# A change to a kernel

A Trainium2 kernel in raw Bass. Each change is traced through the code before it is run; then its result is given, and at the end why.

## The inputs

From the reference program:

~~~python
D_MODEL = 1024
BATCH = 1
SEQ = 128
DEPTH = 2
DEC_BATCH = 1
DEC_SEQ = 256
PAST_LEN = 128
GRID_W = 64
N_MIX = (DEPTH + 1) // 2
N_CONV = DEPTH // 2
MLA_HEADS = 8
MLA_NOPE = 64
MLA_ROPE = 32
MLA_V = 64
Q_LORA = 384
KV_LORA = 256
ROPE_BASE = 10000.0
Q_BLOCK = 128
RET_HEADS = 8
RET_DK = 64
RET_DV = 64
RET_CHUNK = 128
EVEN_SPLITS = (Q_LORA, KV_LORA, MLA_ROPE, RET_HEADS * RET_DK, RET_HEADS * RET_DK,
               RET_HEADS * RET_DV, RET_HEADS * RET_DV)
IN_EVEN = sum(EVEN_SPLITS)
MIX_WIDTH = MLA_HEADS * MLA_V + RET_HEADS * RET_DV
CONV_W = 3
D_FF = 2816
N_EXPERTS = 8
TOP_K = 2
D_FF_EXPERT = 2816
ALPHA = (2.0 * DEPTH) ** 0.25
BETA = (8.0 * DEPTH) ** -0.25
kernel_name = 'hybrid_mla_retention_shortconv_diffusion_step'
~~~

The reference program's inputs, by name, type and shape:

~~~text
x_prompt: float32 [1, 128, 1024]
x_sample: float32 [1, 256, 1024]
c: float32 [1, 1024]
cache_ckv: float32 [1, 1, 128, 256]
cache_kpe: float32 [1, 1, 128, 32]
state_ret_fwd: float32 [1, 1, 8, 64, 64]
state_ret_bwd: float32 [1, 1, 8, 64, 64]
c_ctx: float32 [1024]
w_mod: float32 [2, 1024, 6144]
b_mod: float32 [2, 6144]
ln_g: float32 [2, 2, 1024]
ln_b: float32 [2, 2, 1024]
w_in_mix: float32 [1, 1024, 2720]
q_a_gain: float32 [1, 384]
kv_a_gain: float32 [1, 256]
w_q_b: float32 [1, 384, 768]
w_kv_b: float32 [1, 256, 1024]
ret_decay_fwd: float32 [1, 8]
ret_decay_bwd: float32 [1, 8]
w_out_mix: float32 [1, 1024, 1024]
w_in_conv: float32 [1, 1024, 3072]
conv_w: float32 [1, 3, 1024]
w_out_conv: float32 [1, 1024, 1024]
ffn_gate: float32 [1, 1024, 2816]
ffn_up: float32 [1, 1024, 2816]
ffn_down: float32 [1, 2816, 1024]
router_w: float32 [1, 1024, 8]
router_b: float32 [1, 8]
exp_gate: float32 [1, 8, 1024, 2816]
exp_up: float32 [1, 8, 1024, 2816]
exp_down: float32 [1, 8, 2816, 1024]
~~~

## The kernel

This version passes the check below. Parts that the changes do not touch are left out, as marked.

~~~python
from contextlib import ExitStack
import numpy as np
import concourse.bass as bass
from concourse import mybir
from concourse.bass import ds
F32 = mybir.dt.float32
F32R = mybir.dt.float32r
I32 = mybir.dt.int32
ALU = mybir.AluOpType
ACT = mybir.ActivationFunctionType
AX = mybir.AxisListType.X
P = 128
D = 1024
KD = D // P
TILES = 3
T_ALL = TILES * P
# ... lines 17 to 25 left out
ATT_SCALE = float(NOPE + ROPE) ** -0.5
RET_SCALE = float(DV) ** -0.5
# ... lines 28 to 30 left out
C_RK, C_RV, C_RG = C_RQ + HD, C_RQ + 2 * HD, C_RQ + 3 * HD
# ... lines 32 to 34 left out
RAW = 3
# ... lines 36 to 42 left out
CHUNK_PAIRS = [(0, 1), (2, 3), (4, 5), (6, 7), (8, 9), (10,)]
# ... lines 44 to 51 left out
MOD_CHUNKS = [(layer, v, h) for layer in (0, 1) for v in range(6) for h in (0, 1)]
# ... lines 53 to 62 left out
MOD_LAST = [22, 23]
MOD_COLUMNS = [15, 10, 11] + list(MOD_IN_CONV.values())
MOD_ORDER = (MOD_FIRST + MOD_IN_PROJ + MOD_AFTER_PROJ + MOD_MID + MOD_COLUMNS)
GATES = (4, 5, 10, 11, 16, 17)
MOD_POSTS = [sum(2 if MOD_CHUNKS[g][1] % 3 == 2 else 1 for g in MOD_ORDER[:i]) for i in range(len(MOD_ORDER) + 1)]
# ... lines 68 to 95 left out
STREAM, AT = _stream()
U_MOE = len(STREAM)
# ... lines 98 to 101 left out
def expert_unit(u):
# ... lines 103 to 117 left out
R_COND, R_QG, R_CONVW, R_BMOD = 0, 16, 19, 43
# ... lines 119 to 160 left out
def weight_unit(w, n, expert=None):
    def halves(mat, c0, width, k0, nk):
        half = (nk + 1) // 2
        src = mat.rearrange("(k p) n -> p k n", p=P)
        return [(b - a, src[:, k0 + a:k0 + b, c0:c0 + width]) for a, b in ((0, half), (half, nk))]
# ... lines 166 to 168 left out
    def ffn(gate, up, down, i):
        for phase in (0, 1):
            pairs, downs = PHASE_PAIRS[phase], PHASE_DOWN[phase]
            if i < 2 * len(pairs):
                chunk = CHUNK_PAIRS[PHASE_CHUNKS[phase][i // 4]]
                c, k0 = chunk[0] * PAIR, 4 * (i % 2)
                if len(chunk) == 2:
                    return halves((gate, up)[i % 4 // 2], c, WIDE, k0, 4)
                return [(4, m.rearrange("(k p) n -> p k n", p=P)[:, k0:k0 + 4, c:c + PAIR]) for m in (gate, up)]
            i -= 2 * len(pairs)
            if i < len(downs):
                return rows(down, 2 * pairs[0] + 2 * i)
            i -= len(downs)
# ... lines 182 to 207 left out
def build(nc, t, outs):
    ctx = ExitStack()
    with ctx:
        sems = {}
        def sem(name):
            if name not in sems:
                sems[name] = ctx.enter_context(nc.semaphore(name))
            return sems[name]
        KB = 1024
# ... lines 217 to 236 left out
        R_H, R_G, R_P, R_Y = region(24 * KB), region(24 * KB), region(36 * KB), region(12 * KB)
        R_S = region(9 * KB)
# ... lines 239 to 259 left out
        ident = cst("ident")
# ... lines 261 to 271 left out
        H_tok = [place(f"H_{x}", [P, TILES, D], F32R, R_H, o * KB) for x, o in (("hi", 0), ("lo", 12))]
# ... lines 273 to 294 left out
        gT = [place(f"gT_{x}", [P, KD, T_ALL], F32R, R_G, o * KB) for x, o in (("hi", 0), ("lo", 12))]
# ... lines 296 to 308 left out
        hfT = place("hfT", [P, KD, T_ALL], F32, R_P, 0)
# ... lines 310 to 316 left out
        g_rows = place("g_rows", [P, D], F32, R_S, 4608)
        g_rows_more = place("g_rows_more", [P, D], F32, R_P, 14 * KB)
        h_full = place("h_full", [P, TILES, D], F32, R_P, 0)
# ... lines 320 to 345 left out
        ps = ctx.enter_context(nc.psum_tensor("ps", [P, 8, 512], F32))
# ... lines 347 to 374 left out
                self.behind = [eng.alloc_register(f"{name}_{what}") for what in ("tiles", "parts", "halves")]
# ... lines 376 to 415 left out
        class Weights:
            def __init__(self, pe, n, e=None):
                pe.wait_ge(sem("w_ready"), val(2 * n + 2, 2 * FFN_UNITS, e))
                self.hi, self.lo = w_hi[:, n % SPLIT, :], w_lo[:, n % SPLIT, :]
            def used(self, ins):
                ins.then_inc(sem("w_used"), 1)
# ... lines 422 to 442 left out
        def _(sp):
            def load(n, e=None):
                for (nk, src), (part, cols) in zip(weight_unit(t, n, e), enumerate(unit_parts(n))):
# ... lines 446 to 448 left out
                    dst = raw[:, n % RAW, cols].rearrange("p (k n) -> p k n", k=nk)
# ... lines 450 to 484 left out
            for i in range(TILES):
                sp.wait_ge(sem(f"y_ready{i}"), 1)
                dst = outs[0][0] if i == 0 else outs[1][0, (i - 1) * P:i * P, :]
# ... lines 488 to 572 left out
                    pool.wait_ge(sem("post_done"), MOD_POSTS[GATE_PLACE[k] + 2])
# ... lines 574 to 585 left out
        def _(pe):
# ... lines 587 to 593 left out
                        pe.wait_ge(sem("post_done"), MOD_POSTS[place_])
# ... lines 595 to 606 left out
                        pe.wait_ge(sem("post_done"), MOD_POSTS[place_])
# ... lines 608 to 616 left out
            def mod_post(g, conds=(0, 1)):
                place_ = MOD_ORDER.index(g)
                pe.wait_ge(sem("m4_ready"), place_ + 1)
                posts = MOD_POSTS[place_]
                if posts >= 1:
                    pe.wait_ge(sem("post_done"), posts)
                if g in GATES:
                    pe.wait_ge(sem("selrow_ready"), 1)
                    pe.wait_ge(sem("m4_lo"), GATES.index(g) + 1)
                    hi, lo = gate_parts(g)
                    for cond in (0, 1):
                        mm(ps[:, 7 - cond, :], selrow[:, cond, :], hi, start=True, stop=False)
                        mm(ps[:, 7 - cond, :], selrow[:, cond, :], lo, start=False,
                           stop=True).then_inc(sem("post_ready"), 1)
                elif MOD_CHUNKS[g][1] % 3 == 2:
                    for cond in conds:
                        if cond:
                            pe.wait_ge(sem("post_done"), posts + 1)
                        mm(ps[:, 7, :], selrow[:, cond, :].bitcast(F32), mod_sums(g),
                           start=True, stop=True).then_inc(sem("post_ready"), 1)
                else:
                    for k in range(4):
                        last = mm(ps[:, 7, 2 * k:2 * k + 2], mod_sums(g)[:, k * P:(k + 1) * P], cst("selcol"),
                                  start=True, stop=True)
                    last.then_inc(sem("post_ready"), 1)
# ... lines 642 to 649 left out
            def turn_x(k, tiles=range(TILES)):
                for i in tiles:
                    if k:
                        pe.wait_ge(sem("x_ready"), TILES * (k - 1) + i + 1)
                    for half in (0, 1):
                        for j in range(4):
                            kc = 4 * half + j
                            last = nc.tensor.transpose(ps[:, 2 * i + half, j * P:(j + 1) * P],
                                                       X[:, i, kc * P:(kc + 1) * P], ident)
                        last.then_inc(sem("xT_ready"), 1)
# ... lines 660 to 664 left out
            pe.wait_ge(sem("rows_in"), 16 * 6)
# ... lines 666 to 702 left out
            pe.wait_ge(sem("post_done"), MOD_POSTS[MOD_ORDER.index(MOD_AFTER_MLA[0])])
# ... lines 704 to 808 left out
                        pe.wait_ge(sem("post_done"), MOD_POSTS[MOD_ORDER.index(MOD_AFTER_MLA[0]) + 1])
# ... lines 810 to 942 left out
            pe.wait_ge(sem("post_done"), MOD_POSTS[MOD_ORDER.index(MOD_COLUMNS[0])])
            turn_mix(range(4))
            def down(src, widths, unit, acc, tiles, first, last_phase, ready, e=None, by_tile=False, between=lambda: None,
# ... lines 946 to 978 left out
                both = [None, None]
# ... lines 980 to 1008 left out
            for _ in down(mixT, [2] * 4, lambda j: U_OUT0 + j, all_banks, TILES, True, True, ready_mix, by_tile=True,
                          between=lambda: turn_x(1, (0,))):
                pass
            turn_x(1, (1,))
            def ffn(src, unit, tiles, e, before_unit=lambda u: None, before_tile=lambda u, i: None,
                    after_unit=lambda u: None, after_phase=lambda phase: None, between=lambda: None):
# ... lines 1015 to 1017 left out
                single = tiles == 1
                acc = (lambda i, half: 2 + half) if single else all_banks
                def turn_prod(c):
# ... lines 1021 to 1023 left out
                    if e is None and c == PHASE_PAIRS[1][0]:
                        pe.wait_ge(sem("post_done"), MOD_POSTS[MOD_ORDER.index(MOD_IN_CONV[2])])
                    if pairs0 + prev >= 0 and prev >= 0:
                        pe.wait_ge(sem("pT_lo"), val(pairs0 + prev + 1, per, e))
                    for i in range(tiles):
# ... lines 1029 to 1031 left out
                        for j in (0, 1):
                            last = nc.tensor.transpose(ps[:, b, o + j * P:o + j * P + rows],
                                                       prod[i][0:rows, cols + j * P:cols + (j + 1) * P], ident[0:rows, 0:rows])
                    last.then_inc(sem("pT_turned"), 1)
                u = 0
                for phase in (0, 1):
                    pairs = PHASE_PAIRS[phase]
                    waiting = []
                    for c in PHASE_CHUNKS[phase]:
                        wide = len(CHUNK_PAIRS[c]) == 2
                        if c > PHASE_CHUNKS[phase][0]:
                            pe.wait_ge(sem("sg_ready"), val(chunks0 + c, per_chunk, e))
                        def halves(w, q, i):
                            half, b = q % 2, q // 2 * tiles + i
                            for k in range(4):
                                out = ps[:, b, :] if wide else ps[:, b, :].rearrange("p (s n) -> p s n", s=2)
                                ws = [x[:, k * WIDE:(k + 1) * WIDE] if wide else
                                      x.rearrange("p (s k n) -> p k s n", s=2, k=4)[:, k] for x in (w.hi, w.lo)]
                                group = half == 0 and k == 0, half == 1 and k == 3
                                if i and second_is_half(tiles, e):
                                    last = product_halves(out, src[0][:, 4 * half + k, i * P:(i + 1) * P], ws, *group)
                                else:
                                    last = product3(out, [x[:, 4 * half + k, i * P:(i + 1) * P] for x in src], ws, *group)
                            return last
                        first_two = e is None and c == 0
                        if first_two:
                            both = [None, None]
                            for i in range(tiles):
                                for q in (0, 1):
                                    if i == 0:
                                        both[q] = Weights(pe, unit(q), e)
                                    before_tile(q, i)
                                    last = halves(both[q], q, i)
                                    if i == tiles - 1:
                                        both[q].used(last)
                            u = 2
                        for q in range(2 if first_two else 0, 4 if wide else 2):
                            before_unit(u)
                            w = Weights(pe, unit(u), e)
                            for i in range(tiles):
                                last = halves(w, q, i)
                            w.used(last)
                            if waiting:
                                turn_prod(waiting.pop(0))
                            after_unit(u)
                            u += 1
                        waiting = list(CHUNK_PAIRS[c])
                    if not single and phase == 0:
# ... lines 1080 to 1085 left out
                    for d_ in down(prodT, PHASE_DOWN[phase], lambda j, u=u: unit(u + j), acc, tiles, phase == 0 or not single,
                                   phase == 1 or not single, ready, e, by_tile=e is None and phase == 1,
                                   between=between, second_banks=None if single else last_products,
# ... lines 1089 to 1091 left out
                        after_unit(u + d_)
                        before_unit(u + d_ + 1)
                    u += len(PHASE_DOWN[phase])
                    after_phase(phase)
# ... lines 1096 to 1115 left out
            ffn(hT, dense_unit, TILES, None, dense_mods, dense_input, after_phase=dense_phase,
                between=lambda: turn_x(2, (0,)))
            turn_x(2, (1,))
            both = [None, None]
# ... lines 1120 to 1142 left out
            for n in range(2, 12):
                f, third = n // 3, n % 3
                w = Weights(pe, AT["conv", (f, third)])
                for j in (0, 1):
                    if f == 1 and third:
                        pe.wait_ge(sem((None, "by_ready", "z_ready")[third]), j + 1)
                    elif f >= 2:
                        done = 2 * (f - 2) if third == 0 else 2 * (f - 1)
                        pe.wait_ge(sem(("conv_c_in", "z_ready", "by_ready")[third]), done + j + 1)
                    elif f == 0:
                        pe.wait_ge(sem("z_tok_ready"), 2)
                    bank = 2 * third + j if f else 2 + j
                    for k in range(KD):
                        cols = slice(k * 256 + j * P, k * 256 + (j + 1) * P)
                        last = product3(ps[:, bank, 0:T_ALL], (w.hi[:, cols], w.lo[:, cols]),
# ... lines 1158 to 1162 left out
                w.used(last)
                if n in MOD_CONV_POST:
                    mod_post(MOD_CONV_POST[n])
                if n in MOD_IN_CONV:
                    column_products(MOD_IN_CONV[n])
            def ready_conv(k):
                if k == 0:
                    pe.wait_ge(sem("by_lo"), KD)
# ... lines 1171 to 1193 stand in the diff
                mm(ps[:, 6, lag * N_EXP:TILES * N_EXP], rank_tab[:, 1 if lag else 0, :],
                   rt[:, 0, 0:TILES - lag, :], start=lag == 0, stop=lag == TILES - 1)
# ... lines 1196 to 1205 stand in the diff
                    cols = slice(half * 512, half * 512 + 512)
                    for x in (0, 1):
                        for i in range(TILES):
                            last = mm(ps[:, bank + half, :], sel[:, i, :], H_tok[x][:, i, cols],
                                      start=x + i == 0, stop=x == 1 and i == TILES - 1)
                    last.then_inc(sem("g_out"), 1)
            def next_rows(g, bank):
                pe.wait_ge(sem("sel_ready"), g + 1)
                for i in range(TILES):
                    last = mm(ps[:, bank, 0:1], sel[:, i, :].bitcast(F32), cst("token")[:, i:i + 1],
                              start=i == 0, stop=i == TILES - 1)
                last.then_inc(sem("g_out"), 2)
            def turn_rows(g, bank, rows):
                for half in (0, 1):
                    pe.wait_ge(sem("g_in"), g * 2 + 2)
                    for k in range(4):
                        kc = 4 * half + k
                        last = nc.tensor.transpose(ps[:, bank + half, k * P:(k + 1) * P],
# ... lines 1224 to 1235 stand in the diff
                pe.wait_ge(sem("g_lo"), tiles0 * 2 + 2)
                if tiles > 1:
                    if e:
                        pe.wait_ge(sem("y_staged"), tiles0)
                    for s in range(1, tiles):
                        g = tiles0 + s
                        gather(g, bank)
                        turn_rows(g, bank, g_rows_more)
                        pe.wait_ge(sem("g_hi"), g * 2 + 2)
                        pe.wait_ge(sem("g_lo"), g * 2 + 2)
                def between(u):
                    if u == COUNT_AT:
                        route.load(e + 1)
                    if tiles == 2 and u == SECOND_PHASE + 1:
                        pe.wait_ge(sem("y_part"), parts0 + tiles)
                    if e and tiles == 1 and u == 2:
                        pe.wait_ge(sem("y_staged"), tiles0)
                    elif e == N_EXP - 1:
                        pass
                    elif u == (GATHER_AT if tiles == 3 else GATHER_AT - 2):
                        if tiles == 3:
                            pe.wait_ge(sem("pT_lo"), val(PAIRS + PAIRS, PAIRS, e))
                        next_rows(tiles0 + tiles, bank)
                    elif u == GATHER_AT + 2:
                        pe.wait_ge(sem("rows_landed"), 16 * (e + 1))
                        turn_rows(tiles0 + tiles, bank, g_rows)
                def sums_out(phase):
                    if tiles == 1:
                        return
                    if phase == 0:
                        pe.wait_ge(sem("y_part"), parts0 + (1 if tiles == 2 else tiles))
                    else:
                        pe.wait_ge(sem("y_staged"), tiles0 + 1)
                ffn(gT, expert_unit, tiles, e, after_unit=between, after_phase=sums_out)
            for e in range(N_EXP):
                route.by_tiles(e, expert)
        @block.scalar
        def _(act):
            split = splitter(lambda n: act_split(act, n))
            step = [0]
# ... lines 1276 to 1279 left out
            def mod_copy(g):
                act.wait_ge(sem("w_used"), AT["mod", g] + 2)
                dst = gate_parts(g)[0] if g in GATES else mod_sums(g)
                nc.scalar.copy(dst, ps[:, 6, :]).then_inc(sem("m4_ready"), 1)
            def column_copy(g):
                act.wait_ge(sem("column_used"), 2 * column_unit(g, 1) + 2)
                dst = gate_parts(g)[0] if g in GATES else mod_sums(g)
                nc.scalar.copy(dst, ps[:, 6, :]).then_inc(sem("m4_ready"), 1)
            def modulations(chunks):
                for g in chunks:
# ... lines 1290 to 1297 stand in the diff
                    act.wait_ge(sem("xT_ready"), done + 1)
                    if dst is None:
                        if n >= 2:
                            act.wait_ge(sem("hT_ready"), done - 1)
                        out = hf[:, n % 2, :, :]
                    else:
                        out = dst[:, 4 * half:4 * half + 4, cols]
                    cond = min(i, 1)
                    for j in range(4):
                        k = 4 * half + j
                        last = nc.scalar.activation(out[:, j, :], ps[:, n, j * P:(j + 1) * P], ACT.Identity,
                                                    bias=mod_col[:, shift, k, cond:cond + 1],
                                                    scale=mod_col[:, scale, k, cond:cond + 1])
                    last.then_inc(sem("hf_ready"), 1)
                    if dst is None:
                        act.wait_ge(sem("hf_ready"), done + 1)
                        nc.scalar.copy(hT[0][:, 4 * half:4 * half + 4, cols], out).then_inc(sem("hT_hi"), 1)
                    if n == 1:
                        after_first()
            act.wait_ge(sem("cond_turned"), 1)
            chain(nc.scalar.activation(cond_f[:, :], ps[:, 0, 0:16], ACT.Silu))
            nc.scalar.copy(cond_hi[:, :], cond_f[:, :]).then_inc(sem("cond_hi"), 1)
            act.wait_ge(sem("cols_ready"), 1)
            nc.scalar.copy(cols1[:, :], ps[:, 1, 96:208]).then_inc(sem("cols_done"), 1)
            nc.scalar.copy(cols0[:, 0:91], ps[:, 1, 0:91]).then_inc(sem("cols_done"), 1)
            modulations(MOD_FIRST)
            act.wait_ge(sem("post_done"), MOD_POSTS[len(MOD_FIRST)])
            modulate(0, 0, 1)
            act.wait_ge(sem("const_in"), 16)
            nc.scalar.copy(selrow[:, :, :], cst("selrow").rearrange("p (c n) -> p c n", c=2)).then_inc(sem("selrow_ready"), 1)
            for c, (c0, width) in enumerate(PROJ_CHUNKS[:2]):
# ... lines 1329 to 1333 left out
                nc.scalar.copy(proj[:, :, c0:c0 + width], ps[:, c * 3:c * 3 + 3, 0:width]).then_inc(sem("proj_in"), 1)
# ... lines 1335 to 1349 left out
            for m in range(KKV + KQ):
                act.wait_ge(sem("lat_turned"), m + 1)
                b = 6 + m % 2
                if m < KKV:
                    nc.scalar.copy(ckvT[0][:, m, :], ps[:, b, :]).then_inc(sem("lat_hi"), 1)
                else:
                    k = m - KKV
                    nc.scalar.activation(qnT[0][:, k, :], ps[:, b, 0:T_ALL], ACT.Copy,
                                         scale=cols0[:, R_QG + k:R_QG + k + 1]).then_inc(sem("lat_hi"), 1)
            act.wait_ge(sem("lat_turned"), 6)
            nc.scalar.copy(kpeT[0][:, :], ps[:, 7, :]).then_inc(sem("lat_hi"), 1)
            split(U_KV)
            for m in range(15):
# ... lines 1363 to 1372 left out
                if m < 2:
                    nc.scalar.copy(V01[:, m, :], ps[:, b, :]).then_inc(sem("mla_in"), 1)
                elif m < 4:
                    nc.scalar.copy(V23[:, m - 2, :], ps[:, b, :]).then_inc(sem("mla_in"), 1)
                elif m < 8:
                    nc.scalar.copy(kNT[0][:, m - 4, :], ps[:, b, :]).then_inc(sem("mla_in"), 1)
                elif m < 11:
                    nc.scalar.copy(qR[:, m - 8, :], ps[:, b, 0:HEADS * ROPE]).then_inc(sem("mla_in"), 1)
                else:
                    nc.scalar.copy(qNT[0][:, m - 11, :], ps[:, b, 0:T_ALL]).then_inc(sem("mla_in"), 1)
            for k in range(2):
                act.wait_ge(sem("qR_turned"), k + 1)
                nc.scalar.copy(qRT[0][:, k, :], ps[:, 3 + k, 0:T_ALL]).then_inc(sem("qRT_hi"), 1)
            modulations(MOD_AFTER_MLA)
            def ret_proj_in(m):
# ... lines 1388 to 1396 left out
                nc.scalar.activation(proj[:, i, c0:c0 + HD], ps[:, i, :], ACT.Silu if c0 == C_RG else ACT.Copy,
                                     scale=RET_SCALE if c0 == C_RK else 1.0).then_inc(sem("ret_proj_in"), 1)
            for m in range(TILES * HEADS):
# ... lines 1400 to 1406 left out
                nc.scalar.activation(E[:, m % 2, 0:w_], ps[:, 3 + m % 2, 0:w_], ACT.Exp, bias=mx[:, m % 2, 1:2],
                                     scale=ATT_SCALE, accum_out=den[:, i, h:h + 1]).then_inc(sem("e_ready"), 1)
# ... lines 1409 to 1429 left out
            def mask_exps(heads):
                for m in heads:
                    nc.scalar.activation(mask[:, m, :], lags[:, 0, :], ACT.Exp, scale=lg[:, m:m + 1])
                    nc.scalar.activation(mask_b[:, m, :], lags[:, 1, :], ACT.Exp, scale=lg[:, 8 + m:9 + m]).then_inc(sem("mask_exp"), 1)
# ... lines 1434 to 1447 left out
            nc.scalar.copy(s_ctx[:, :, :], ps[:, 2, :].rearrange("p (h v) -> p h v", h=HEADS)).then_inc(sem("sctx_ready"), 1)
# ... lines 1449 to 1451 left out
            for i in range(TILES):
                act.wait_ge(sem("ret_out"), i + 1)
                nc.scalar.copy(mix[1][:, i, :], ps[:, 3 + i, :]).then_inc(sem("ret_in"), 1)
            def mix_hi(chunks):
                for k in chunks:
                    act.wait_ge(sem("mix_turned"), k + 1)
                    nc.scalar.copy(mixT[0][:, k, :], ps[:, 6 + k % 2, 0:T_ALL]).then_inc(sem("mixT_hi"), 1)
# ... lines 1459 to 1467 left out
            def ffn(unit, tiles, e, splits, after_phase, halves0=None):
# ... lines 1469 to 1482 left out
                for phase in (0, 1):
                    waiting = []
                    for c in PHASE_CHUNKS[phase]:
                        wide = len(CHUNK_PAIRS[c]) == 2
                        for q in range(4 if wide else 2):
# ... lines 1488 to 1492 left out
                            if q == 1:
                                act.wait_ge(sem("w_used"), val(unit(u - 1) + 1, FFN_UNITS, e))
# ... lines 1495 to 1520 left out
            modulate(2, 4, 5, after_first=lambda: split(AT["conv", (0, 1)], 0))
            split(AT["conv", (0, 0)])
            for i in range(TILES):
# ... lines 1524 to 1527 left out
                nc.scalar.copy(c_tok[:, i, :], ps[:, 2 * i, 0:2 * P]).then_inc(sem("c_tok_in"), 1)
            for n in range(12):
                f, third = n // 3, n % 3
                unit = AT["conv", (f, third)]
                split(unit)
                for j in (0, 1):
                    if third == 0 and f:
                        if j == 0:
                            act.wait_ge(sem("conv_out"), n - 1)
                        else:
                            act.wait_ge(sem("w_used"), unit + 1)
                        act.wait_ge(sem("z_ready"), 2 * (f - 1) + j + 1)
                        nc.scalar.copy(conv_c[:, j, :], ps[:, j, 0:T_ALL]).then_inc(sem("conv_c_in"), 1)
                    elif third == 2:
                        act.wait_ge(sem("by_ready"), 2 * f + j + 1)
# ... lines 1543 to 1561 stand in the diff
            nc.scalar.activation(small[:, 8:8 + TILES], small[:, 0:TILES], ACT.Exp).then_inc(sem("gate_exp"), 1)
            def rows_in(g, bank, rows):
                for half in (0, 1):
                    act.wait_ge(sem("g_out"), g * 2 + (half + 1))
                    nc.scalar.copy(rows[:, 512 * half:512 * half + 512], ps[:, bank + half, :]).then_inc(sem("g_in"), 1)
            def gathered_hi(g, bank, s, n=P):
                for half in (0, 1):
                    act.wait_ge(sem("g_turned"), g * 2 + (half + 1))
                    nc.scalar.copy(gT[0][:, 4 * half:4 * half + 4, s * P:s * P + n],
# ... lines 1571 to 1576 stand in the diff
            route = Routed(act, mybir.EngineType.Activation, "act")
            def expert(tiles, e, tiles0, parts0, halves0):
                bank = 6 if tiles == 3 else 4
                if tiles > 1:
                    for s in range(1, tiles):
                        g = tiles0 + s
                        rows_in(g, bank, g_rows_more)
                        gathered_hi(g, bank, s, HALF if second_is_half(tiles, e) else P)
                def splits(u):
# ... lines 1586 to 1588 left out
                    if u == GATHER_AT + 3 and e < N_EXP - 1:
                        gathered_hi(tiles0 + tiles, bank, 0)
                def stage(phase, u):
                    if tiles == 1 and phase == 0:
                        return
                    if e and (tiles == 1 or phase == 0):
                        act.wait_ge(sem("y_landed"), tiles0 * 16)
                    if tiles == 1 or phase == 0:
                        act.wait_ge(sem("w_used"), val(expert_unit(u), FFN_UNITS, e))
                    for s in range(tiles):
                        out = Y[:, s, :].rearrange("p (a n) -> p a n", a=2)
                        if phase == 0:
                            nc.scalar.copy(out, ps[:, 2 * s:2 * s + 2, :]).then_inc(sem("y_part"), 1)
                            continue
                        if tiles == 1:
                            nc.scalar.copy(out, ps[:, 2:4, :]).then_inc(sem("y_staged"), 1)
                        act.wait_ge(sem("y_staged"), tiles0 + (s + 1))
# ... lines 1606 to 1614 left out
            for i in range(TILES):
                act.wait_ge(sem(f"y_in{i}"), 32)
                nc.scalar.activation(Y[:, i, :], Y[:, i, :], ACT.Copy, scale=wt[:, 0, i:i + 1]).then_inc(sem("y_weighted"), 1)
        @block.vector
        def _(dve):
# ... lines 1620 to 1628 left out
            def gate_lo(g):
                if g not in low_part_done:
                    hi, lo = gate_parts(g)
                    dve.wait_ge(sem("m4_ready"), MOD_ORDER.index(g) + 1)
                    tt(lo, ps[:, 6, :], hi.bitcast(F32), ALU.subtract).then_inc(sem("m4_lo"), 1)
                    low_part_done.add(g)
            def mod_out(g, conds=(0, 1)):
                layer, v, half = MOD_CHUNKS[g]
                posts = MOD_POSTS[MOD_ORDER.index(g)]
                if v % 3 == 2:
                    if g in GATES:
                        gate_lo(g)
                    if half == 0:
                        dve.wait_ge(sem("gbias_in"), 16 * (2 * layer + v // 3 + 1))
                    for cond in conds:
                        dve.wait_ge(sem("post_ready"), posts + cond + 1)
                        cols = slice(half * 512, half * 512 + 512)
                        bias = gate_bias_mid if g in MOD_MID else gate_bias_last if g in MOD_LAST else gate_bias
                        bank = 7 - cond if g in GATES else 7
                        tt(gate_bc[:, cond, cols], ps[:, bank, :], bias[:, cols], ALU.add).then_inc(sem("post_done"), 1)
                else:
                    dve.wait_ge(sem("post_ready"), posts + 1)
                    bcol = (cols0[:, R_BMOD:R_BMOD + 48] if layer == 0 else cols1[:, 0:48])
                    b = bcol[:, v * KD + 4 * half:v * KD + 4 * half + 4].unsqueeze(2).broadcast_to([P, 4, 2])
                    src = ps[:, 7, 0:8].rearrange("p (k c) -> p k c", c=2)
                    slot = 4 * layer + 2 * (v // 3) + v % 3
                    stt(mod_col[:, slot, 4 * half:4 * half + 4, :], src, float(v % 3), b, ALU.add, ALU.add).then_inc(sem("post_done"), 1)
# ... lines 1656 to 1665 left out
            def fold(k, posts):
                shift, scale = mod_col[:, 2 * (k + 1), :, :], mod_col[:, 2 * (k + 1) + 1, :, :]
                g, b = (cols1[:, 48 + 32 * v + 8 * k:56 + 32 * v + 8 * k].unsqueeze(2).broadcast_to([P, KD, 2]) for v in (0, 1))
                dve.wait_ge(sem("post_done"), posts)
# ... lines 1670 to 1672 left out
                tt(scale, scale, g, ALU.mult).then_inc(sem("folded"), 1)
            def full_rows(k, i):
                rows = ln_rows if k < 2 else ln_rows_late
                dve.wait_ge(sem("xT_ready"), 2 * TILES * (k + 2))
                dve.wait_ge(sem("ln_rows_in"), 32 * (k + 1))
                tt(X[:, i, :], X[:, i, :], rows[:, 0, :], ALU.mult).then_inc(sem("x_scaled"), 1)
                dve.wait_ge(sem("x_scaled"), TILES * k + i + 1)
                tt(X[:, i, :], X[:, i, :], rows[:, 1, :], ALU.add).then_inc(sem("x_full"), 1)
            def input_lo(norm, i):
                for half in (0, 1):
                    n = 2 * i + half
                    part = (slice(None), slice(4 * half, 4 * half + 4), slice(i * P, (i + 1) * P))
                    dve.wait_ge(sem("hT_hi"), 2 * TILES * norm + n + 1)
                    tt(hT[1][part], hf[:, n % 2, :, :], hT[0][part].bitcast(F32), ALU.subtract).then_inc(sem("hT_ready"), 1)
            def layer_norm(k, summed, ready):
                halves = lambda ap: ap.rearrange("p (a n) -> p a n", a=2)
# ... lines 1689 to 1703 left out
                def normalise(i):
# ... lines 1705 to 1711 left out
                    ts(X[:, i, :], X[:, i, :], mv[:, i, 0:1], mv[:, i, 3:4], ALU.subtract, ALU.mult).then_inc(sem("x_ready"), 1)
# ... lines 1713 to 1794 left out
            for m in range(KKV + KQ):
                dve.wait_ge(sem("lat_hi"), m + 1)
                b = 6 + m % 2
                if m < KKV:
                    tt(ckvT[1][:, m, :], ps[:, b, :], ckvT[0][:, m, :].bitcast(F32), ALU.subtract).then_inc(sem("lat_lo"), 1)
                else:
                    k = m - KKV
                    stt(qnT[1][:, k, :], ps[:, b, 0:T_ALL], cols0[:, R_QG + k:R_QG + k + 1],
                        qnT[0][:, k, :].bitcast(F32), ALU.mult, ALU.subtract).then_inc(sem("lat_lo"), 1)
# ... lines 1804 to 1940 left out
            def mix_lo(chunks):
                for k in chunks:
                    dve.wait_ge(sem("mixT_hi"), k + 1)
                    tt(mixT[1][:, k, :], ps[:, 6 + k % 2, 0:T_ALL], mixT[0][:, k, :].bitcast(F32), ALU.subtract).then_inc(sem("mixT_ready"), 1)
# ... lines 1945 to 1954 left out
            def ffn(unit, tiles, e, splits, after_phase, halves0=None):
# ... lines 1956 to 1973 left out
                for phase in (0, 1):
                    waiting = []
                    for c in PHASE_CHUNKS[phase]:
                        wide = len(CHUNK_PAIRS[c]) == 2
                        n = WIDE if wide else PAIR
                        def add_halves(out, both, step):
                            nc.vector.tensor_copy(out, both[HALF:P]).then_inc(sem("half_step"), 1)
                            dve.wait_ge(sem("half_step"), halves0 + (step + 1))
                            tt(out, both[0:HALF], out, ALU.add).then_inc(sem("half_step"), 1)
                        for q in range(4 if wide else 2):
# ... lines 1984 to 1987 left out
                            if q == 2 and second_is_half(tiles, e):
                                dve.wait_ge(sem("w_used"), val(unit(u - 1), FFN_UNITS, e))
                                add_halves(prod[1][0:HALF, 0:n], ps[:, 1, 0:n], 4 * c)
                        if not wide and second_is_half(tiles, e):
                            dve.wait_ge(sem("w_used"), val(unit(u - 1) + 1, FFN_UNITS, e))
# ... lines 1993 to 1995 left out
                        dve.wait_ge(sem("w_used"), val(unit(u - 1) + 1, FFN_UNITS, e))
# ... lines 1997 to 2017 left out
            def first_sums(i):
                dve.wait_ge(sem("post_done"), MOD_POSTS[MOD_ORDER.index(MOD_IN_CONV[2])])
# ... lines 2020 to 2052 left out
            for n in range(12):
                f, third = n // 3, n % 3
                unit = AT["conv", (f, third)]
# ... lines 2056 to 2064 left out
                for j in (0, 1):
                    k = 2 * f + j
                    bank = ps[:, 2 * third + j if f else 2 + j, :]
                    if third == 1:
                        if f == 0:
                            dve.wait_ge(sem("z_turned"), 2)
                        else:
# ... lines 2072 to 2074 left out
                            else:
                                dve.wait_ge(sem("w_used"), unit + 1)
                        for z0, t0, nt in spans:
# ... lines 2078 to 2080 left out
                            else:
                                last = tt(z, bank[:, t0:t0 + nt], conv_c[:, j, t0:t0 + nt], ALU.mult)
# ... lines 2083 to 2091 left out
                    elif third == 2:
                        if j == 0:
                            dve.wait_ge(sem("conv_out"), n - 1)
                        else:
                            dve.wait_ge(sem("w_used"), unit + 1)
                        tt(conv_y[:, j, :], bank[:, 0:T_ALL], conv_y[:, j, :], ALU.mult).then_inc(sem("by_ready"), 1)
                        dve.wait_ge(sem("by_hi"), k + 1)
                        tt(byT[1][:, k, :], conv_y[:, j, :], byT[0][:, k, :].bitcast(F32), ALU.subtract).then_inc(sem("by_lo"), 1)
                if n in (2, 4, 6):
                    full_rows(1, n // 2 - 1)
            fold(2, MOD_POSTS[MOD_ORDER.index(22)])
# ... lines 2103 to 2111 stand in the diff
            b8 = lambda ap: ap.unsqueeze(1).broadcast_to([P, TILES, N_EXP])
            dve.wait_ge(sem("rtr_in"), 32)
            chain(tt(R(1), ps[:, 6, 0:24].rearrange("p (i n) -> p i n", i=TILES), b8(rt_bias[:, :]), ALU.add))
            m1, m2, ix = small[:, 32:35], small[:, 36:39], small[:, 40:43]
            def best(logits, top, eq, one):
                chain(nc.vector.tensor_reduce(top, logits, AX, ALU.max))
                chain(tt(eq, logits, per_tile(top), ALU.is_equal))
# ... lines 2119 to 2121 left out
            best(R(1), m1, R(2), R(3))
            chain(stt(R(4), R(3), -1e30, R(1), ALU.mult, ALU.add))
            best(R(4), m2, R(2), R(5))
# ... lines 2125 to 2135 stand in the diff
            chain(stt(pm, ps[:, 6, 0:24].rearrange("p (i n) -> p i n", i=TILES), 1.0, R(0), ALU.add, ALU.mult))
            chain(ts(pm, pm, -1.0, None, ALU.add))
            chain(nc.vector.tensor_copy(R(1)[:, 0, :], ps[:, 6, 24:32]))
# ... lines 2139 to 2142 left out
            def gathered_lo(g, bank, s, beside=False):
                n = HALF if beside else P
                for half in (0, 1):
                    ks, hi = slice(4 * half, 4 * half + 4), slice(s * P, s * P + n)
                    out = gT[0][:, ks, s * P + n:s * P + 2 * n] if beside else gT[1][:, ks, hi]
                    dve.wait_ge(sem("g_hi"), g * 2 + (half + 1))
# ... lines 2149 to 2155 stand in the diff
            chain(ts(wt[:, 0, :], ex, 1.0, None, ALU.add))
            chain(nc.vector.reciprocal(wt[:, 0, :], wt[:, 0, :]))
            chain(tt(wt[:, 1, :], ex, wt[:, 0, :], ALU.mult))
            chain(tt(R(2), pm, b8(cst("row8")), ALU.add))
            for r, one in enumerate((R(3), R(5))):
                chain(tt(R(6 + r), R(2), one, ALU.mult))
# ... lines 2162 to 2169 stand in the diff
                bank = 6 if tiles == 3 else 4
                if tiles > 1:
                    for s in range(1, tiles):
                        g = tiles0 + s
                        dve.wait_ge(sem("g_out"), g * 2)
# ... lines 2175 to 2182 stand in the diff
                    g, at = tiles0 + tiles, (GATHER_AT if tiles == 3 else GATHER_AT - 2)
                    if e == N_EXP - 1:
                        pass
                    elif u == at - 1:
                        dve.wait_ge(sem("g_out"), g * 2)
                        select(g, 0, slice(e + 1, e + 2))
                    elif u == at + 1:
# ... lines 2190 to 2192 left out
                        nc.vector.tensor_copy(row_at[:, :], ps[:, bank, 0:1]).then_inc(sem("row_ready"), 1)
                        dve.nop().then_inc(sem("g_in"), 2)
                    elif u == GATHER_AT + 3:
                        gathered_lo(g, bank, 0)
                def way_back(phase, u):
                    if tiles == 1 or phase == 0:
                        return
                    dve.wait_ge(sem("w_used"), val(expert_unit(u), FFN_UNITS, e))
                    for s in range(tiles):
# ... lines 2202 to 2211 left out
                        added.then_inc(sem("y_staged"), 1)
# ... lines 2213 to 2223 left out
def kernel(**inputs):
# ... lines 2225 to 2237 left out
    outs = [nc.dram_tensor(f"out_{i}", s, mybir.dt.from_np(np.dtype(d)), kind="ExternalOutput").ap()
# ... lines 2239 to 2242 left out
~~~

## The check

Each version is built for the chip and then run in the instruction-level simulator with its race detector on. The run must end, and the outputs must be finite and agree with the reference within bounds. A version can fail by a data race, a semaphore race, a deadlock, NaN or inf, wrong values, a read of memory that it has not written, or a refusal by the build. The simulator fills memory that was never written with NaN and refuses most reads of bytes that still belong to an earlier tile. The race detector takes semaphore waits and drains, with what follows from them, as order. Queue order serves between TensorE's matmuls and transposes, except in the row-tile case below; on another engine it does not order a compute instruction's write after an earlier compute instruction's read, whatever the distance. It also counts as data races, when nothing orders them, two engines on one PSUM bank and 32-partition quadrant, reads included; two matmuls from different row tiles of one tiling mode into one bank and quadrant; and two Pool instructions in which different Q7 cores both read or both write the same 16 partitions, the cores being counted from each operand's start partition. A wait on an engine's compute instruction covers its earlier compute instructions. Most reads of SBUF or PSUM bytes last written under another tensor's name are refused, padding included.

## Change 1, to the kernel above

~~~diff
--- before.py
+++ after.py
@@ -1171,23 +1171,26 @@
             for _ in down(byT, [2] * 4, lambda j: U_OUT1 + j, all_banks, TILES, True, True, ready_conv, by_tile=True,
                           between=lambda: turn_x(3, (0,))):
                 pass
-            mod_post(MOD_LAST[0], (0,))
-            pe.wait_ge(sem("rtr_in"), 32)
-            turn_x(3, (1,))
-            for i in range(TILES):
+            def logits(i):
                 pe.wait_ge(sem("hf_ready"), 3 * 2 * TILES + 2 * i + 2)
-                if i == 1:
-                    turn_x(3, (2,))
                 for k in range(KD):
                     last = mm(ps[:, 6, i * N_EXP:(i + 1) * N_EXP], hfT[:, k, i * P:(i + 1) * P], rtr_w[:, k, :],
                               start=k == 0, stop=k == KD - 1)
-            last.then_inc(sem("logits_out"), 1)
-            for n in range(2 * TILES):
-                i, q = n // 2, n % 2
-                for k in range(4):
-                    last = nc.tensor.transpose(ps[:, n, k * P:(k + 1) * P],
-                                               hfT[:, 4 * q + k, i * P:(i + 1) * P], ident)
-                last.then_inc(sem("Ht_turned"), 1)
+                if i == TILES - 1:
+                    last.then_inc(sem("logits_out"), 1)
+            def turn_back(i):
+                for q in (0, 1):
+                    for k in range(4):
+                        last = nc.tensor.transpose(ps[:, 2 * i + q, k * P:(k + 1) * P],
+                                                   hfT[:, 4 * q + k, i * P:(i + 1) * P], ident)
+                    last.then_inc(sem("Ht_turned"), 1)
+            pe.wait_ge(sem("rtr_in"), 32)
+            turn_x(3, (1,))
+            logits(0), turn_back(0)
+            turn_x(3, (2,))
+            logits(1), turn_back(1)
+            logits(2), turn_back(2)
+            mod_post(MOD_LAST[0], (0,))
             pe.wait_ge(sem("chosen"), 1)
             pe.wait_ge(sem("ranks_in"), 16)
             for lag in range(TILES):
@@ -1196,10 +1199,9 @@
             for j in range(TILES):
                 last = mm(ps[:, 6, 3 * N_EXP:4 * N_EXP], rank_tab[:, 1, :], rt[:, 0, j, :], start=j == 0, stop=j == TILES - 1)
             last.then_inc(sem("ranks_out"), 1)
-            mod_post(MOD_LAST[0], (1,))
             pe.wait_ge(sem("Ht_hi"), 2 * TILES)
             pe.wait_ge(sem("Ht_lo"), 2 * TILES)
-            pe.wait_ge(sem("h_in"), 2 * TILES)
+            pe.wait_ge(sem("h_in"), 2)
             def gather(g, bank):
                 pe.wait_ge(sem("sel_ready"), g + 1)
                 for half in (0, 1):
@@ -1224,12 +1226,13 @@
                                                    rows[:, kc * P:(kc + 1) * P], ident)
                     last.then_inc(sem("g_turned"), 1)
             gather(0, 4)
+            mod_post(MOD_LAST[0], (1,))
+            turn_rows(0, 4, g_rows)
             mod_post(MOD_LAST[1], (0,))
-            turn_rows(0, 4, g_rows)
-            mod_post(MOD_LAST[1], (1,))
             pe.wait_ge(sem("counts_ready"), 1)
             route = Routed(pe, mybir.EngineType.PE, "pe")
-            pe.wait_ge(sem("post_done"), MOD_POSTS[-1])
+            mod_post(MOD_LAST[1], (1,))
+            pe.wait_ge(sem("h_in"), 2 * TILES)
             def expert(tiles, e, tiles0, parts0, halves0):
                 bank = 6 if tiles == 3 else 4
                 pe.wait_ge(sem("g_hi"), tiles0 * 2 + 2)
@@ -1290,8 +1293,8 @@
                     split(AT["mod", g])
                     split(AT["mod", g] + 1)
                     mod_copy(g)
-            def modulate(norm, shift, scale, dst=None, after_first=lambda: None):
-                for n in range(2 * TILES):
+            def modulate(norm, shift, scale, dst=None, after_first=lambda: None, tiles=range(TILES)):
+                for n in range(2 * tiles[0], 2 * tiles[-1] + 2):
                     i, half = n // 2, n % 2
                     done = 2 * TILES * norm + n
                     cols = slice(i * P, (i + 1) * P)
@@ -1543,19 +1546,21 @@
                         nc.scalar.copy(byT[0][:, 2 * f + j, :], conv_y[:, j, :]).then_inc(sem("by_hi"), 1)
                 if n in MOD_IN_CONV:
                     column_copy(MOD_IN_CONV[n])
-            for u in range(4):
+            def tokens_hi(i):
+                for q in (0, 1):
+                    act.wait_ge(sem("Ht_turned"), 2 * i + q + 1)
+                    nc.scalar.copy(H_tok[0][:, i, q * 512:(q + 1) * 512], ps[:, 2 * i + q, :]).then_inc(sem("Ht_hi"), 1)
+            for u in range(3):
                 split(U_OUT1 + u)
-            split(U_MOE)
             act.wait_ge(sem("folded"), 3)
-            modulate(3, 6, 7, dst=hfT)
-            for n in range(2 * TILES):
-                i, q = n // 2, n % 2
-                act.wait_ge(sem("Ht_turned"), n + 1)
-                nc.scalar.copy(H_tok[0][:, i, q * 512:(q + 1) * 512], ps[:, n, :]).then_inc(sem("Ht_hi"), 1)
-            for n in range(2 * TILES):
-                i, q = n // 2, n % 2
-                act.wait_ge(sem("Ht_lo"), n + 1)
-                nc.scalar.copy(h_full[:, i, q * 512:(q + 1) * 512], ps[:, n, :]).then_inc(sem("h_in"), 1)
+            modulate(3, 6, 7, dst=hfT, tiles=(0, 1))
+            split(U_MOE, 1)
+            tokens_hi(0)
+            modulate(3, 6, 7, dst=hfT, tiles=(2,))
+            tokens_hi(1), tokens_hi(2)
+            for i in (2, 0, 1):
+                nc.scalar.copy(h_full[:, i, 0:512], ps[:, 2 * i, :]).then_inc(sem("h_in"), 1)
+                nc.scalar.copy(h_full[:, i, 512:D], ps[:, 2 * i + 1, :]).then_inc(sem("h_in"), 1)
             act.wait_ge(sem("h_in"), 2 * TILES)
             act.dma_start(h_dram.rearrange("(i p) n -> p i n", p=P), h_full[:, :, :]).then_inc(sem("h_landed"), 16)
             act.wait_ge(sem("chosen_max"), 1)
@@ -1571,6 +1576,7 @@
                                    ps[:, bank + half, :].rearrange("p (k n) -> p k n", k=4)[:, :, 0:n]).then_inc(sem("g_hi"), 1)
             rows_in(0, 4, g_rows)
             gathered_hi(0, 4, 0)
+            split(U_MOE)
             act.wait_ge(sem("h_landed"), 16)
             act.wait_ge(sem("y_filled"), 16 * N_EXP)
             act.wait_ge(sem("counts_ready"), 1)
@@ -2103,9 +2109,13 @@
             for u in range(4):
                 split(U_OUT1 + u, AHEAD if u < 3 else 1)
             layer_norm(2, acc, sums_ready(2, U_OUT1 + 3))
-            split(U_MOE)
-            mod_out(MOD_LAST[0], (0,))
-            full_rows(2, 0)
+            def tokens_lo(i):
+                for q in (0, 1):
+                    dve.wait_ge(sem("Ht_hi"), 2 * i + q + 1)
+                    tt(H_tok[1][:, i, q * 512:(q + 1) * 512], ps[:, 2 * i + q, :],
+                       H_tok[0][:, i, q * 512:(q + 1) * 512].bitcast(F32), ALU.subtract).then_inc(sem("Ht_lo"), 1)
+            split(U_MOE, 1)
+            tokens_lo(0)
             dve.wait_ge(sem("logits_out"), 1)
             R = lambda j: rt[:, j, :, :]
             per_tile = lambda ap: ap.unsqueeze(2).broadcast_to([P, TILES, N_EXP])
@@ -2125,11 +2135,7 @@
             tt(R(0), R(3), R(5), ALU.add).then_inc(sem("chosen"), 1)
             dve.wait_ge(sem("chosen"), 1)
             tt(small[:, 0:TILES], m2, m1, ALU.subtract).then_inc(sem("chosen_max"), 1)
-            for n in range(2 * TILES):
-                i, q = n // 2, n % 2
-                dve.wait_ge(sem("Ht_hi"), n + 1)
-                tt(H_tok[1][:, i, q * 512:(q + 1) * 512], ps[:, n, :],
-                   H_tok[0][:, i, q * 512:(q + 1) * 512].bitcast(F32), ALU.subtract).then_inc(sem("Ht_lo"), 1)
+            tokens_lo(1), tokens_lo(2)
             dve.wait_ge(sem("ranks_out"), 1)
             chain(nc.vector.memset(posm[:, :, N_EXP:], -1.0))
             pm = posm[:, :, 0:N_EXP]
@@ -2149,7 +2155,7 @@
                     tt(out, ps[:, bank + half, :].rearrange("p (k n) -> p k n", k=4)[:, :, 0:n],
                        gT[0][:, ks, hi].bitcast(F32), ALU.subtract).then_inc(sem("g_lo"), 1)
             select(0, 0, slice(0, 1))
-            mod_out(MOD_LAST[0], (1,))
+            mod_out(MOD_LAST[0], (0,))
             nc.vector.tensor_copy(counts[:, :], R(1)[:, 0, :]).then_inc(sem("counts_ready"), 1)
             dve.wait_ge(sem("gate_exp"), 1)
             ex = small[:, 8:11]
@@ -2162,8 +2168,11 @@
                 chain(nc.vector.tensor_reduce(small[:, 16 + 4 * r:16 + 4 * r + TILES], R(6 + r), AX, ALU.add))
                 chain(nc.vector.tensor_copy(y_at[:, r, :], small[:, 16 + 4 * r:16 + 4 * r + TILES]))
             dve.nop().then_inc(sem("y_at_ready"), 1)
-            mod_out(MOD_LAST[1])
+            mod_out(MOD_LAST[0], (1,))
+            mod_out(MOD_LAST[1], (0,))
             gathered_lo(0, 4, 0)
+            mod_out(MOD_LAST[1], (1,))
+            split(U_MOE)
             dve.wait_ge(sem("counts_ready"), 1)
             route = Routed(dve, mybir.EngineType.DVE, "dve")
             def expert(tiles, e, tiles0, parts0, halves0):
@@ -2175,8 +2184,8 @@
                         select(g, s, slice(e, e + 1))
                         gathered_lo(g, bank, s, second_is_half(tiles, e))
                 def splits(u):
-                    if e == 0 and 1 <= u < TILES:
-                        full_rows(2, u)
+                    if e == 0 and 1 <= u <= TILES:
+                        full_rows(2, u - 1)
                     split_in_loop(dve, dve_split, u, e)
                     if u == COUNT_AT:
                         route.load(e + 1)
~~~

### Trace

1. Hunks in order.
 - PE tail of layer 1: `mod_post(MOD_LAST[0], (0,))` (bank 7) moves behind the logits (bank 6) and the turn-backs. These become `logits(i), turn_back(i)` per tile, with banks 2i and 2i+1 and semaphores `logits_out` and `Ht_turned`.
 - PE ranks: `mod_post(MOD_LAST[0], (1,))` leaves, and the `h_in` wait falls from 6 to 2.
 - PE gather: the posts are placed between `gather(0, 4)`, `turn_rows` and the routing. `post_done >= MOD_POSTS[-1]` goes and `h_in >= 6` comes.
 - ACT `modulate` gets a `tiles` argument.
 - ACT tail: three `split` calls instead of four, `split(U_MOE, 1)`, `tokens_hi(i)`, and `h_full` copies in order 2, 0, 1 without `Ht_lo` waits.
 - ACT: `split(U_MOE)` after `gathered_hi(0, 4, 0)`.
 - DVE: `tokens_lo` is split up. `mod_out` for chunks 22 and 23 moves later, `split(U_MOE)` moves later, and `full_rows(2, 0)` moves into expert 0 at u = 1.

2. Does `logits(0)` overwrite bank 6 while an older reader is still there, now that the `m4_ready` wait of `mod_post` comes later? `logits(0)` waits `hf_ready >= 18 + 0 + 2 = 20`. ACT posts that from `modulate`, behind its last `column_copy` of bank 6, and a wait on an ACT instruction covers its earlier ones. The ACT reader is closed by the `hf_ready` wait. DVE `gate_lo` for the gates 16 and 17 precedes its normalise in `layer_norm(2, ...)`, because the gates feed it, though that body is left out. `x_ready` would cover it.

3. `turn_back(0)` writes banks 0 and 1. ACT `modulate` read them at n = 0, 1, which is `hf_ready` 19 and 20, and PE waits for 20. `turn_x(3, (2,))` writes banks 4 and 5 after `x_ready >= 9`. `logits(1)` waits for 22, so `turn_back(1)` on banks 2 and 3 is behind n = 2, 3. `logits(2)` waits for 24, so banks 4 and 5 are free for `turn_back(2)`. All PE rewrites are behind ACT's reads.

4. Can the new order block? ACT `modulate(..., tiles=(0, 1))` runs n = 0..3 and needs `xT_ready` up to 22. PE posts that from `turn_x(3, (1,))`, before it waits on anything of tile 1. `tokens_hi(0)` needs `Ht_turned` 1 and 2, posted by `turn_back(0)`, which needs only `hf_ready` 20. Then `modulate(tiles=(2,))` runs n = 4, 5 with `xT_ready` 23 and 24, and PE gets there without ACT's `Ht_hi`. DVE `tokens_lo(0)` needs `Ht_hi` 2, and then `logits_out` comes. No cycle so far.

5. PE after that: `mod_post(22, (0,))` needs earlier posts only, then `chosen`. DVE posts `chosen` before it needs `ranks_out`. `tokens_lo(1), tokens_lo(2)` need `Ht_hi` up to 6 from ACT, which depends on `Ht_turned` 6. PE has already issued that. This also goes through.

6. Now the `h_full` copies. The old ACT code had `act.wait_ge(sem("Ht_lo"), n + 1)` before `nc.scalar.copy(h_full[...], ps[:, n, :])`. That wait ordered ACT's second read of bank n after DVE's read of bank n. The new code is `tokens_hi(1), tokens_hi(2)`, then `for i in (2, 0, 1): nc.scalar.copy(h_full[:, i, 0:512], ps[:, 2 * i, :])` and its second half, with no wait between.

7. The DVE side for the same banks: `tokens_lo(2)` waits `Ht_hi >= 5` and reads `ps[:, 4, :]`, then waits for 6 and reads `ps[:, 5, :]`. `Ht_hi` 5 comes from ACT's `tokens_hi` copy of bank 4, and 6 from its copy of bank 5. ACT's next instruction reads bank 4 again into `h_full[:, 2, 0:512]`. DVE's read of bank 4 is ordered after `Ht_hi` 5 and before nothing ACT waits for.

8. Is there another line that orders them? ACT's waits between its last `tokens_hi` wait (`Ht_turned >= 6`) and the `h_full` copies: none. `Ht_turned` 6 is PE's, and before it PE waited only on `rtr_in`, `x_ready` and `hf_ready`. `x_ready` stems from DVE's layer norm, before `tokens_lo`. In the other direction, DVE waits for `Ht_hi`, `logits_out`, `ranks_out`, but not `h_in`. So ACT's reads of banks 4 and 5 and DVE's reads of the same banks stand without order.

9. Do plain reads matter? The Trainium skill's page "PSUM — Partial Sum Buffer" says that a ScalarE read and a VectorE read of one bank and 32-partition quadrant in the same window raise a collision, reads against reads included, and return wrong data. Both operands here cover all 128 partitions and the whole bank, so every quadrant is shared. The check counts that as a data race.

10. Other trips: i = 0 reads banks 0 and 1, which DVE reads in `tokens_lo(0)` after `Ht_hi` 1 and 2. That is usually long past in time, yet no semaphore says so. i = 1 reads banks 2 and 3; DVE reaches `tokens_lo(1)` only after the top-2 chain, so its read can fall on either side of ACT's. All six banks are exposed.

11. `h_full` shares R_P from byte 0 with `hfT`. Its first copy is behind `Ht_turned >= 6`, so all PE reads of `hfT` (logits and transposes) are over. That overlay is safe.

12. `gather(0, 4)` writes banks 4 and 5 after `h_in >= 2` and `Ht_lo >= 6`. The first two `h_in` posts are tile 2, banks 4 and 5. `H_tok` is complete by `Ht_hi` and `Ht_lo` 6. The reduced count matches the order 2, 0, 1, and banks 0 to 3 are covered by the later `h_in >= 6`.

13. The removed `post_done >= MOD_POSTS[-1]`: bank 7 is last read by DVE `mod_out(23, (1,))`. With three tiles, `gather` writes banks 6 and 7 after `sel_ready`, which DVE posts later than that read. The wait on `sel_ready` covers it.

14. Posts 22 and 23 pair up: PE order 22/0, 22/1, 23/0, 23/1, and DVE order the same. PE's 23/1 waits `posts + 1`, met by DVE's 23/0. `counts_ready` is posted after DVE 22/0, whose product PE issued before `chosen`. No cycle. The splitter body and AHEAD are left out, so the moved `split` calls cannot be counted exactly.

15. Weighing: the one finding is the dropped `Ht_lo` wait, which leaves ACT's `h_full` reads and DVE's `tokens_lo` reads of the same banks unordered on every schedule. Nothing printed blocks earlier. The forecast is a data race on PSUM banks, with banks 4 and 5 the likeliest to be reported.

Verdict before the run: it fails with a data race (chance of passing: 4 in 100).

### Result

The version failed with a data race.

~~~text
PsumBankConflict: PSUM bank conflict (core 0): Activation READ(ps) and the earlier DVE READ(ps) both use PSUM bank 0, partitions 0-31, and nothing orders them: the earlier instruction is DVE instruction #674 and engine Activation is only synchronized with DVE instructions through #671.
Prior Instruction I-37389 : DVE TensorTensor wait:S[Ht_hi]>=1 out=[dt.float32r@H_lo_84_set:[[3072, 128], [1, 512]]] in=[dt.float32@ps_set:[[4096, 128], [1, 512]], dt.float32@H_hi_83_set:[[3072, 128], [1, 512]]] op=AluOpType.subtract  update:S[Ht_lo]++1
Current Instruction I-29623 : ACT TensorCopy out=[dt.float32@h_full_143_set:[[3072, 128], [1, 512]]] in=[dt.float32@ps_set:[[4096, 128], [1, 512]]]  update:S[h_in]++1
~~~

## Trying a fix

Steps 8 and 10 found it: the message's ACT read is the `h_full` copy of bank 0, the DVE read #674 is `tokens_lo(0)` behind `Ht_hi` 1, and #671 precedes it. Because tile 2 goes first, one wait for `Ht_lo` 6 before the loop covers all six banks.

~~~diff
--- before.py
+++ after.py
@@ -1559,4 +1559,5 @@
             modulate(3, 6, 7, dst=hfT, tiles=(2,))
             tokens_hi(1), tokens_hi(2)
+            act.wait_ge(sem("Ht_lo"), 2 * TILES)
             for i in (2, 0, 1):
                 nc.scalar.copy(h_full[:, i, 0:512], ps[:, 2 * i, :]).then_inc(sem("h_in"), 1)
~~~

The wait puts all six DVE reads before ACT's second reads. DVE reaches `Ht_lo` 6 needing only `Ht_hi`, `logits_out` and its own chain, none of which depends on `h_in` or on ACT's later code, so no cycle arises. What remains is a fault hidden so far in the moved posts, splits or `full_rows`, whose buffers rest partly on left-out lines; the printed order looks sound. Chance of passing: 84 in 100.

The patched version passed the check.

The run confirms that the wait removes the race and that no fault hidden behind it shows in the check; the patched version was not run on a chip. It cures the fault. `Ht_lo` 6 covers all six banks whatever the order of the copies; with tile 2 first, the copy of bank 4 waits for more than it needs, since `Ht_lo` 5 would do for it. The forecast's "needing only `Ht_hi`, `logits_out` and its own chain" is false: DVE also waits `rtr_in` >= 32, and it first calls `split(U_MOE, 1)`, whose body is left out.

## Why change 1 failed

The deciding rule is in the stated check: two engines on one PSUM bank and quadrant need an order, reads included. Before the change, `act.wait_ge(sem("Ht_lo"), n + 1)` stood before the copy of bank n and was the only printed line giving it.

The Trainium skill's "PSUM — Partial Sum Buffer" reports `PSUM_COLLISION` and wrong data for overlapping ScalarE and VectorE reads. On a chip the reads could raise that error and return wrong data where they overlap; whether the named pair overlaps is not shown.

The trace in hindsight. The verdict before the run was right. Steps 6 to 8 decided it for banks 4 and 5, and step 10 for the named bank 0; step 9 gave the rule for two reads. Step 15 is false in "banks 4 and 5 the likeliest to be reported": the message names bank 0, which step 10 had listed as exposed. Likely ACT copied bank 4 before DVE had read it. Step 4 is false in "before it waits on anything of tile 1": `turn_x(3, (1,))` first waits `x_ready` >= 3 * 2 + 1 + 1 = 8. Its "which needs only `hf_ready` 20" is false too: in PE's queue `turn_back(0)` also stands behind that wait and behind `rtr_in` >= 32. Step 5's "needs earlier posts only" omits the `m4_ready` wait. Step 13 covers only three tiles and rests on the left-out body of `select`; steps 2 and 14 also lean on left-out lines. Step 12's match of `h_in` >= 2 to the order 2, 0, 1 carries over to the patched version, which keeps both and passed.

To carry over. When copies out of PSUM are reordered and a per-bank wait disappears, check each bank for another engine's access, read or write, that the wait ordered, and recheck which banks a reduced count on the copies' semaphore now covers.
